# A change to a kernel

A Trainium2 kernel in raw Bass. Each change is traced through the code before it is run; then its result is given, and at the end why.

## The inputs

From the reference program:

~~~python
D_MODEL = 1024
BATCH = 1
SEQ = 512
DEPTH = 1
DEC_BATCH = 1
DEC_SEQ = 64
PAST_LEN = 256
CHUNK = 64
QBLOCK = 128
HEAD_DIM = 64
A_HEADS = 8
A_KV_HEADS = 2
IDX_HEADS = 8
IDX_DIM = 64
B_HEADS = 4
TOPK_MAX = 256
D_FF = -(-8 * D_MODEL // (3 * 256)) * 256
ROPE_THETA = 10000.0
EPS = 1e-6
A_WIDTH = A_HEADS * HEAD_DIM
A_KV_WIDTH = A_KV_HEADS * HEAD_DIM
IDX_Q_WIDTH = IDX_HEADS * IDX_DIM
B_QK_WIDTH = B_HEADS * 2 * HEAD_DIM
B_V_WIDTH = B_HEADS * 2 * HEAD_DIM
IN_SPLITS = (A_WIDTH, A_KV_WIDTH, A_KV_WIDTH, IDX_Q_WIDTH, IDX_DIM, IDX_HEADS,
             B_QK_WIDTH, B_QK_WIDTH, B_V_WIDTH, D_MODEL, D_MODEL)
IN_COLS = sum(IN_SPLITS)
SPLIT_POINTS = tuple(sum(IN_SPLITS[:i + 1]) for i in range(len(IN_SPLITS) - 1))
IDX_SCALE = (IDX_HEADS * IDX_DIM) ** -0.5
ATTN_SCALE = HEAD_DIM ** -0.5
kernel_name = 'hybrid_dsa_diff_stream_encoder_step'
_drawn_inputs = setup_inputs
def setup_inputs(seed: int = 0) -> dict:
    key = jax.random.key(seed)
    ks = jax.random.split(key, 32)
    D = D_MODEL
    def nrm(k, shape, scale):
        return jax.random.normal(k, shape, jnp.float32) * scale
    return {
        'x_prompt': nrm(ks[0], (BATCH, SEQ, D), 1.0),
        'x_sample': nrm(ks[1], (DEC_BATCH, DEC_SEQ, D), 1.0),
        'cache_a_k': nrm(ks[2], (DEPTH, DEC_BATCH, PAST_LEN, A_KV_HEADS, HEAD_DIM), 1.0),
        'cache_a_v': nrm(ks[3], (DEPTH, DEC_BATCH, PAST_LEN, A_KV_HEADS, HEAD_DIM), 1.0),
        'cache_idx_k': nrm(ks[4], (DEPTH, DEC_BATCH, PAST_LEN, IDX_DIM), 1.0),
        'cache_b_k': nrm(ks[5], (DEPTH, DEC_BATCH, PAST_LEN, B_HEADS, 2, HEAD_DIM), 1.0),
        'cache_b_v': nrm(ks[6], (DEPTH, DEC_BATCH, PAST_LEN, B_HEADS, 2 * HEAD_DIM), 1.0),
        'c_prompt': nrm(ks[7], (BATCH, D), 1.0),
        'c_sample': nrm(ks[8], (DEC_BATCH, D), 1.0),
        'w_ada': nrm(ks[9], (DEPTH, D, 6 * D), 0.5 * D ** -0.5),
        'b_ada': nrm(ks[10], (DEPTH, 6 * D), 0.02),
        'g_pre_mix': 1.0 + nrm(ks[11], (DEPTH, D), 0.05),
        'g_post_mix': 1.0 + nrm(ks[12], (DEPTH, D), 0.05),
        'g_pre_ffn': 1.0 + nrm(ks[13], (DEPTH, D), 0.05),
        'g_post_ffn': 1.0 + nrm(ks[14], (DEPTH, D), 0.05),
        'w_in': nrm(ks[15], (DEPTH, D, IN_COLS), D ** -0.5),
        'lam_q1': nrm(ks[16], (DEPTH, HEAD_DIM), 0.1),
        'lam_k1': nrm(ks[17], (DEPTH, HEAD_DIM), 0.1),
        'lam_q2': nrm(ks[18], (DEPTH, HEAD_DIM), 0.1),
        'lam_k2': nrm(ks[19], (DEPTH, HEAD_DIM), 0.1),
        'w_o_a': nrm(ks[20], (DEPTH, A_WIDTH, D), A_WIDTH ** -0.5),
        'w_o_b': nrm(ks[21], (DEPTH, B_V_WIDTH, D), B_V_WIDTH ** -0.5),
        'w_out': nrm(ks[22], (DEPTH, D, D), D ** -0.5),
        'w_gate': nrm(ks[23], (DEPTH, D, D_FF), D ** -0.5),
        'w_up': nrm(ks[24], (DEPTH, D, D_FF), D ** -0.5),
        'w_down': nrm(ks[25], (DEPTH, D_FF, D), D_FF ** -0.5),
    }
def setup_inputs(seed=0):
    import zlib
    import numpy as np
    out = dict(_drawn_inputs(seed))
    spreads = {}
    factors = {'g_post_mix': 3.707, 'g_pre_ffn': 2.902, 'g_post_ffn': 3.882}
    for name, (base, spread) in spreads.items():
        noise = np.random.default_rng([zlib.crc32(name.encode()), seed]).standard_normal(out[name].shape)
        drawn = base * np.exp(spread * noise) if base else spread * noise
        out[name] = __import__('jax').numpy.asarray(drawn.astype(out[name].dtype))
    for name, factor in factors.items():
        out[name] = (out[name] * factor).astype(out[name].dtype)
    return out
~~~

## The kernel

This version passes the check below. Parts that the changes do not touch are left out, as marked.

~~~python
import math
from contextlib import ExitStack
import numpy as np
import concourse.bass as bass
from concourse import mybir
F32 = mybir.dt.float32
F32R = mybir.dt.float32r
ALU = mybir.AluOpType
ACT = mybir.ActivationFunctionType
AX = mybir.AxisListType
P = 128
D = 1024
# ... lines 13 to 15 left out
HALF = T // 2
# ... lines 17 to 20 left out
FC = FF // P
# ... lines 22 to 36 left out
N_STD = 4
N_PAIR = FC - N_STD // 2
HX = HALF + 2
QCOL = [0] + [NS + P * i for i in range(4)]
KCOL = [0] + [PAST + NS] * 4
NKEY = [PAST + NS, P, 2 * P, 3 * P, 4 * P]
# ... lines 43 to 46 left out
ROUNDS = [TOPK_S // 8, 0] + [TOPK_P // 8] * 3
MBOFF = [sum(NKEY[:i]) for i in range(5)]
NG = 8
NU = NG * 5
RING, RAW, RAW0 = 3, 3, 7
RAW_A = 6
RAW_V = 7
N_ADA0, N_ADA, QW = 16, 32, 256
ADA_SETS = [(0, 2, 8, 10), (4, 6, 12, 14)] + [tuple(8 * v + 2 * j for j in range(4)) for v in range(2, 6)]
GATES = [(name, d) for d in range(KC) for name in ("ga", "gb")]
FILL_B = [("qb", 1), *GATES[0:2], ("kb", 2), ("qb", 2), *GATES[2:4], ("kb", 3), ("qb", 3), *GATES[4:7],
          ("ka", 0), ("qa", 0), *GATES[7:9]]
FILL_A = [("qa", 1), GATES[9], ("qa", 2), GATES[10], ("qa", 3), *GATES[11:16]]
OT_ORDER = (4, 5, 6, 7, 0, 1, 2, 3)
OT_ACT = (4, 6)
N_FIRST = 2
def plan():
    ch = [("ki", 0)] + [("qi", j) for j in range(4)]
    ch += [("kb", 0), ("qb", 0), ("kb", 1)]
    ch += FILL_B + FILL_A
# ... lines 67 to 72 stand in the diff
T_MADE = ("T1", "T3", "T2", "T4")
CH = plan()
C_OUT = len(CH)
C_GU = C_OUT + KC
C_DN = C_GU + 2 * FC
AT = {c: i for i, c in enumerate(CH)}
ROPES = [c for c in CH if c[0] in ("ki", "qi", "kb", "qb", "ka", "qa")]
ROPE_AT = {c: i for i, c in enumerate(ROPES)}
KTILES = [c for c in ROPES if c[0][0] == "k"]
KT_AT = {c: i for i, c in enumerate(KTILES)}
N_KI = ROPE_AT[("qi", 3)] + 1
N_VEC = ROPE_AT[("qb", 0)] + 1
def slot(c):
    return (c - C_DN + 1) % RING
def raw_slot(c):
    return c % RAW
def schedule():
    s = []
    def project(c, values=()):
        s.extend([("part", AT[c], 0, KC)] * (AT[c] >= N_FIRST) + [("end", AT[c])] + [("vsplit", k) for k in values])
# ... lines 93 to 131 left out
    load = [sum(2.0 if CH[c] in KT_AT else 0.8 for c in split_in[u]) for u in range(20)]
# ... lines 133 to 184 left out
def build(nc, a, o):
    with ExitStack() as ctx:
# ... lines 187 to 236 left out
        off_l2 = h_off + 2 * KC * HX * 4
        xres = [sb(f"xres{h}", [P, KC, HALF], where=off_l2 + h * KC * HX * 4)[0] for h in range(2)]
# ... lines 239 to 307 left out
        for h in range(2):
            f_, n = sb(f"hf1_{h}", [P, KC, HX], F32, n)
# ... lines 310 to 314 left out
        rstd2, _ = sb("rstd2", [P, T], F32, A1)
# ... lines 316 to 325 left out
        off_b = [h_off, h_off + KC * HX * 4, off_l2, off_l2 + KC * HX * 4]
        hh2 = [sb(f"hh2_{h}", [P, KC, HX], F32R, off_b[h])[0] for h in range(2)]
        hl2 = [sb(f"hl2_{h}", [P, KC, HX], F32R, off_b[2 + h])[0] for h in range(2)]
        assert off_b[3] + KC * HX * 4 <= A0
        SLOT, TB, FT = 512 * 4, KH * HX * 4, T * 4
# ... lines 331 to 335 left out
        gbuf, n = sb("gbuf", [P, 3, HX], F32, own_hi_at(A0))
        assert n <= off_k0_lo
        vbuf, n = sb("vbuf", [P, 2, HX], F32, off_k0_lo + SLOT)
# ... lines 339 to 348 left out
        op_hi = [sb(f"op_hi{k}", [P, 512], F32R, off_op[k][0])[0] for k in range(N_PROD)]
        op_lo = [sb(f"op_lo{k}", [P, 512], F32R, off_op[k][1])[0] for k in range(N_PROD)]
        off_t = {"T2": (off_t2, off_ymo), "T1": (off_ymo + TB, off_ymo + 2 * TB), "T3": (off_t3, off_t3 + TB),
                 "T4": (off_whi, off_wlo)}
        t_h = {k: sb(k + "h", [P, KH, HX], F32R, off_t[k][0])[0] for k in T_ORDER}
        t_l = {k: sb(k + "l", [P, KH, HX], F32R, off_t[k][1])[0] for k in T_ORDER}
        t_f = {"T1": hf1[0][:, 0:KH, :], "T4": hf1[0][:, KH:KC, :], "T3": hf1[1][:, 0:KH, :], "T2": hf1[1][:, KH:KC, :]}
        gt, _ = sb("gt", [P, T], F32, off_cos)
        up, n = sb("up", [P, 2, HX], F32, off_sin)
# ... lines 358 to 386 left out
        pj4 = pb("pj", [P, 4, 512])
        pj = [pj4[:, 0:2, :], pj4[:, 2:4, :]]
        lg = pb("lg", [P, 2, 512])
        tb = pb("tb", [P, 512])
        pvb = pb("pvb", [P, 512])
        def sem(name):
            return ctx.enter_context(nc.semaphore(name))
# ... lines 394 to 425 left out
        ix_full, ix_relu, ix_acc = sem("ix_full"), sem("ix_relu"), sem("ix_acc")
        lam_dots, lam_exp = sem("lam_dots"), sem("lam_exp")
        lg_read = sem("lg_read")
        qk_ready, mx_ready, e_ready, p_ready = sem("qk_ready"), sem("mx_ready"), sem("e_ready"), sem("p_ready")
        tr_ready, pt_ready, pt_used, o_ready = (sem("tr_ready"), sem("pt_ready"), sem("pt_used"),
                                                sem("o_ready"))
        on_rms, on_ready, osq_ready = sem("on_rms"), sem("on_ready"), sem("osq_ready")
        ot_hi, ot_lo = sem("ot_hi"), sem("ot_lo")
        m_ready, m_hi, m_lo = sem("m_ready"), sem("m_hi"), sem("m_lo")
        ysq_ready, acc_ready, acc_zero = sem("ysq_ready"), sem("acc_ready"), sem("acc_zero")
        yr_ready = sem("yr_ready")
        last_full, last_out = sem("last_full"), sem("last_out")
        stat3_full, rms3_ready, yr3_ready, x2_ready = (sem("stat3_full"), sem("rms3_ready"), sem("yr3_ready"),
                                                       sem("x2_ready"))
        gg_ready = sem("gg_ready")
        f_ready, f_hi, f_lo = sem("f_ready"), sem("f_hi"), sem("f_lo")
        y7_full, stat_full, rms_ready, shift_ready = sem("y7_full"), sem("stat_full"), sem("rms_ready"), sem("shift_ready")
        sraw_in = [sem(f"sraw_in{i}") for i in range(4)]
        s_ready, st_hi, st_lo, st_full = sem("s_ready"), sem("st_hi"), sem("st_lo"), sem("st_full")
# ... lines 445 to 451 stand in the diff
        takers = []
        tile_of = {}
        def tile(who, *names):
            for name in names:
                tile_of[name] = len(takers)
            takers.append(who)
        tile("A", "stat0")
        for s in SCHED:
            if s[0] == "end":
                tile("A", s[1])
            elif s[0] == "v":
                tile("A", ("v", s[1]))
            elif s[0] == "otr":
                tile("A" if s[2] in OT_ACT else "D", ("otr", s[2]))
        for d in range(KC):
            tile("D", ("ob", d))
            tile("D", ("oa", d))
        T_OUT = len(takers)
        takers += ["A"] * KC
# ... lines 471 to 485 left out
        HALF_SPANS = (((1, 0, NS), (0, NS, HALF)), ((0, HALF, T),))
        COLS = (slice(0, HALF), slice(HALF, T))
        S_BANK = (pvb[:, 0:HALF], lg[:, 0, 0:HALF])
        def two(ap):
            return ap.rearrange("p (a b) -> p a b", a=2)
        def pj_view(n):
            return pj[n % 2][:, :, 0:HALF]
        def parts_of(c):
            return (own_hi[:, :], own_lo[:, :]) if c == C_GU + 1 else (whi[:, slot(c), :], wlo[:, slot(c), :])
        def lo_count(c):
            return c + 1
        def wait_lo(eng, c):
            eng.wait_ge(w_lo, lo_count(c))
        def wait_raw(eng, c):
            eng.wait_ge(raw_in[raw_slot(c)], 16 * (c // RAW + 1))
        def raw_of(c):
            return raw[:, raw_slot(c), :]
        def wait_down(eng, d, k):
            if d >= 0:
                if k == 0:
# ... lines 506 to 518 stand in the diff
        def operand_free(eng, i, k):
            if i:
                eng.wait_ge(st_full, made(i - 1, k))
            elif k == 0:
                eng.wait_ge(pj_full, full(T_OUT + KC - 1))
            elif k < 4:
                eng.wait_ge(stat_full, 4)
            else:
                eng.wait_ge(w_lo, lo_count(C_GU + N_STD - 1))
        def sraw_of(i, m, k):
            return sraw[:, 2 * (i % 2) + m, k * 512:(k + 1) * 512]
        def wait_sraw(eng, i, m):
            eng.wait_ge(sraw_in[2 * (i % 2) + m], 16 * (i // 2 + 1))
        def operand(eng, i, k):
            name = PRODUCTS[k][0]
            if name[0] == "A":
                m, kh = int(name[1]) - 1, int(name[2]) - 1
                wait_sraw(eng, i, m)
                return sraw_of(i, m, kh)
            j = SUMS.index(name)
            eng.wait_ge(s_ready, 4 * i + j + 1)
            return ssum[:, j, :]
# ... lines 541 to 553 left out
        def turns_of(eng, c, r):
# ... lines 555 to 557 left out
            eng.tensor_tensor(zc[:, :], z[:, :], cos[:, :], ALU.mult).then_inc(zc_ready, 1)
            eng.tensor_tensor(zs[:, :], zs[:, :], sin[:, :], ALU.mult).then_inc(zs_ready, 1)
# ... lines 560 to 566 left out
            eng.tensor_tensor(ro[:, r % 2, PAST:KEYS], zc[:, :], zs[:, :], ALU.add).then_inc(rope_o, 1)
# ... lines 568 to 601 left out
        def _(sp):
            def load(c):
# ... lines 604 to 606 left out
                if name is None:
                    src = a["w_s"][S_OUT + c - C_OUT]
                else:
                    src = a["w_s"][W_ROW[name]]
                sp.dma_start(raw[:, raw_slot(c), :], src).then_inc(raw_in[raw_slot(c)], 16)
# ... lines 612 to 682 left out
            for i in range(N_PAIR):
# ... lines 684 to 690 left out
            for d in range(KC):
                for k in range(2):
                    if d:
                        sp.wait_ge(d_lo, 2 * (d - 1) + k + 1)
                    else:
                        wait_pair_lo(sp, N_PAIR - 1)
                    sp.dma_start(rawd[:, k, :], a["w_d"][2 * d + k]).then_inc(down_in[k], 16)
            for h in range(2):
                for i in range(KC // 2):
                    sp.wait_ge(x2_ready, KC // 2 * h + i + 1)
                    for kc in (2 * i, 2 * i + 1):
                        sp.dma_start(o["yT"][kc][:, h * HALF:(h + 1) * HALF], x1[:, kc, h * HALF:(h + 1) * HALF])\
# ... lines 703 to 709 left out
        def _(act):
# ... lines 711 to 719 left out
            for dst, src in ((ident, "ident"), (bada, "bada"), (gains, "gains"), (lamv, "lamv"), (hmask, "hmask")):
                act.dma_start(dst[...], a[src]).then_inc(misc_in, 16)
# ... lines 722 to 724 left out
            def rows(n):
# ... lines 726 to 728 left out
                act.activation(row[:, :], lg[:, n % 2, 0:QW], ACT.Copy).then_inc(ada_sb, 1)
            def rms(tile, dst, n):
                act.wait_ge(pj_full, full(tile))
                act.wait_ge(consts, 3)
                act.activation(two(dst[:, :]), pj_view(tile), ACT.Sqrt, bias=eps[:, 0:1], scale=1.0 / D)\
# ... lines 734 to 774 left out
            def rope_evac(c):
# ... lines 776 to 781 left out
                act.activation(two(z[:, :]), pj_view(n), ACT.Copy)
                act.activation(two(zs[64:128, :]), pj_view(n)[0:64], ACT.Copy)
                act.activation(two(zs[0:64, :]), pj_view(n)[64:128], ACT.Copy).then_inc(pj_act, 1)
# ... lines 785 to 799 left out
            def gate_evac(name, d):
# ... lines 801 to 804 left out
                act.activation(two(gz[i % 2][:, :]), pj_view(n), ACT.Copy).then_inc(pj_act, 1)
# ... lines 806 to 826 left out
            for s in SCHED:
# ... lines 828 to 846 left out
                elif s[0] == "v":
# ... lines 848 to 850 left out
                    act.activation(two(vt[:, blk, :]), pj[tile_of[("v", t)] % 2][:, :, 0:VH], ACT.Copy)\
# ... lines 852 to 855 left out
                elif s[0] == "idx":
# ... lines 857 to 860 left out
                    act.activation(ee[:, 0, ix % 2, 0:NKEY[t]], lg[:, ix % 2, 0:NKEY[t]], ACT.Relu)\
                       .then_inc(ix_relu, 1)
                    ix += 1
                elif s[0] == "exp":
# ... lines 865 to 871 left out
                    for m in range(2):
                        src = lg[:, m, 0:NKEY[t]] if diff else ee[:, u % 3, m, 0:NKEY[t]]
                        ins = act.activation(ee[:, u % 3, m, 0:NKEY[t]], src, ACT.Exp, bias=nmx[:, u, m:m + 1],
# ... lines 875 to 904 left out
            def y_tile(n, d, sq):
                act.wait_ge(pj_full, full(n))
                act.activation(two(sq[:, d, :]), pj_view(n), ACT.Square).then_inc(ysq_ready, 1)
                gained(ymo[:, d, :], 0, n, d, 0)
                gained(ymo[:, d, :], 0, n, d, 1).then_inc(pj_act, 1)
            def gained(dst, norm, n, d, h):
                for w, c0, c1 in HALF_SPANS[h]:
                    ins = act.activation(dst[:, c0:c1], pj[n % 2][:, h, c0 - h * HALF:c1 - h * HALF], ACT.Copy,
# ... lines 913 to 919 left out
            def f_tile(n, d):
                act.wait_ge(pj_full, full(n))
                square_free(d)
                act.activation(two(sq2[d % 3][:, :]), pj_view(n), ACT.Square).then_inc(ysq_ready, 1)
# ... lines 924 to 926 left out
            def last_tile(n, d, h):
                act.wait_ge(last_full, h + 1)
                square_free(d)
                act.activation(sq2[d % 3][:, h * HALF:(h + 1) * HALF], pj[n % 2][:, h, 0:HALF], ACT.Square)\
# ... lines 931 to 933 left out
                act.activation(rms3[:, h * HALF:(h + 1) * HALF], pj[tile_of["stat3"] % 2][:, h, 0:HALF], ACT.Sqrt,
# ... lines 935 to 943 left out
            for h in range(2):
                for d in (KC - 2, KC - 1):
# ... lines 946 to 950 left out
                    act.activation(sq1[:, d, COLS[h]], pj[n % 2][:, h, 0:HALF], ACT.Square).then_inc(ysq_ready, 1)
# ... lines 952 to 957 left out
            act.activation(hf1[1][:, :, HALF:HALF + 2], ada[:, 3 * KC:4 * KC, :], ACT.Copy).then_inc(shift_ready, 1)
            act.wait_ge(pads, 1)
            def scaled(h, kc):
                act.wait_ge(x1_ready, h * KC // 2 + kc // 2 + 1)
                for w, c0, c1 in HALF_SPANS[h]:
                    ins = act.activation(hf1[h][:, kc, c0 - h * HALF:c1 - h * HALF], x1[:, kc, c0:c1], ACT.Copy,
# ... lines 964 to 983 left out
            def operand_hi(i, k):
                src = operand(act, i, k)
                operand_free(act, i, k)
                act.activation(op_hi[k][:, :], src, ACT.Copy).then_inc(st_hi, 1)
# ... lines 988 to 997 left out
            operand_hi(0, 0)
# ... lines 999 to 1001 left out
            def std_silu(t):
# ... lines 1003 to 1005 left out
                ins.then_inc(sg_ready, 1)
            operand_hi(0, 1)
            std_silu(0)
            operand_hi(0, 2)
            operand_hi(0, 3)
            t_split(0)
            operand_hi(0, 4)
            operand_hi(0, 5)
            t_split(1)
            operand_hi(0, 6)
# ... lines 1016 to 1018 left out
            def silu(i):
                act.wait_ge(gt_ready, i + 1)
                for w, c0, c1 in SPANS:
                    ins = act.activation(gt[:, c0:c1], gt[:, c0:c1], ACT.Silu, bias=gbuf[:, 2, HALF + w:HALF + w + 1])
                ins.then_inc(sg_ready, 1)
            def copy_p1(i):
                act.wait_ge(st_full, made(i, 0))
                if i:
                    act.wait_ge(c21_c22, i)
                act.activation(vbuf[:, 1, :], tb[:, 0:HX], ACT.Copy).then_inc(p1_out, 1)
            def hi_down(d, k):
                act.wait_ge(down_in[k], 16 * (d + 1))
                if d:
                    wait_down(act, d - 1, k)
                else:
                    wait_pair_lo(act, N_PAIR - 1)
                    act.wait_ge(st_full, made(N_PAIR - 1, k))
                act.activation(dhi[k][:, :], rawd[:, k, :], ACT.Copy).then_inc(d_hi, 1)
            def f_whole(t0, t1):
                for t in range(t0, t1):
                    act.wait_ge(f_ready, t + 1)
                    act.wait_ge(st_full, made(N_PAIR - 1, FH_AFTER[t]))
# ... lines 1041 to 1050 stand in the diff
            hi_down(0, 1)
            f_whole(4, 12)
            silu(N_PAIR - 1)
            f_whole(12, FC)
            act.activation(scratch[:, 0:1], eps[:, 0:1], ACT.Sqrt)
            act.wait_ge(gg_ready, 4)
            for d in range(KC - 1):
                hi_down(d + 1, 0)
                hi_down(d + 1, 1)
                f_tile(T_DN + d, d)
            for h in range(2):
                last_tile(T_DN + KC - 1, KC - 1, h)
        @block.gpsimd
        def _(pool):
            pool.memset(cf[:, :, :], 0.0).then_inc(consts, 1)
            pool.memset(ones[:, :], 1.0).then_inc(consts, 1)
            pool.memset(eps[:, :], EPS).then_inc(consts, 1)
            def lo(c):
                wait_raw(pool, c)
                pool.wait_ge(w_hi, c + 1)
# ... lines 1071 to 1075 left out
                pool.tensor_tensor(rest, raw_of(c), whole.bitcast(F32), ALU.subtract).then_inc(w_lo, 1)
# ... lines 1077 to 1092 left out
            for d in range(KC):
                pool.wait_ge(m_hi, d + 1)
                if d == KC // 2:
                    pool.wait_ge(g_out[1], 16 * KC)
                pool.tensor_tensor(ml[:, d, :], mt[:, :], mh[:, d, :].bitcast(F32), ALU.subtract).then_inc(m_lo, 1)
                lo(AT[("wo", d)] + RING)
            pool.memset(acc1[:, :], 0.0).then_inc(acc_zero, 1)
            pool.wait_ge(m_lo, KC)
            pool.memset(hf1[0][:, :, HALF:HX], 0.0).then_inc(pads, 1)
            pool.wait_ge(acc_zero, 1)
            def squares(n, d, acc, sq):
                pool.wait_ge(ysq_ready, n * (KC + 2) + d + 1)
                if d:
                    pool.wait_ge(acc_ready, (N_SUM0 if n else KC - 1) + d)
                pool.tensor_tensor(acc[:, :], acc[:, :], sq, ALU.add).then_inc(acc_ready, 1)
            def y_tile(d):
                if d < KC - 2:
                    squares(0, d, acc1, sq1[:, d, :])
            for d in range(KC):
                if d < KC - 1:
                    lo(C_OUT + d + RING)
                y_tile(d)
# ... lines 1115 to 1121 stand in the diff
                    pool.tensor_tensor(op_lo[k][:, :], src, op_hi[k][:, :].bitcast(F32), ALU.subtract).then_inc(st_lo, 1)
                if i == 0:
                    pool.memset(acc2[:, :], 0.0).then_inc(acc_zero, 1)
                    pool.wait_ge(acc_zero, 2)
            def lo_down(d, k):
                pool.wait_ge(down_in[k], 16 * (d + 1))
                pool.wait_ge(d_hi, 2 * d + k + 1)
                if d:
                    wait_down(pool, d - 1, k)
                else:
                    pool.wait_ge(st_full, made(N_PAIR - 1, 2 if k == 0 else 1))
                pool.tensor_tensor(dlo[k][:, :], rawd[:, k, :], dhi[k][:, :].bitcast(F32), ALU.subtract)\
                    .then_inc(d_lo, 1)
            lo_down(0, 0)
            lo_down(0, 1)
            for d in range(KC - 1):
                lo_down(d + 1, 0)
                lo_down(d + 1, 1)
                squares(1, d, acc2, sq2[d % 3][:, :])
        @block.vector
        def _(v):
# ... lines 1143 to 1148 left out
            def ada_columns(n):
# ... lines 1150 to 1152 left out
                for j0, j1 in runs:
                    g, m = ADA_SETS[n][j0], 2 * (j1 - j0)
                    ins = v.tensor_tensor(ada[:, g:g + m, :].rearrange("p (j b) c -> p j b c", b=2), got[:, j0:j1, :, 0:2],
                                          bada[:, g:g + m, :].rearrange("p (j b) c -> p j b c", b=2), ALU.add)
                ins.then_inc(ada_done, 1)
            def scale0(half):
                v.wait_ge(ada_done, half + 1)
                k0, k1 = 4 * half, 4 * half + 4
                for w in range(2):
                    v.scalar_tensor_tensor(out=gs[:, 0, k0:k1, w], in0=ada[:, KC + k0:KC + k1, w], scalar=1.0,
                                           in1=gains[:, 0, k0:k1], op0=ALU.add, op1=ALU.mult).then_inc(gs_ready, 1)
            def normalise(kc):
                v.tensor_tensor(xt[:, kc, :], xt[:, kc, :], rstd0[:, :], ALU.mult).then_inc(xn_ready, 1)
            v.wait_ge(sq_ready, 2)
            v.tensor_tensor(acc0[:, :], sq0[:, 0, :], sq0[:, 1, :], ALU.add).then_inc(acc_ready, 1)
            for kc in range(2, KC):
                v.wait_ge(sq_ready, kc + 1)
                v.wait_ge(acc_ready, kc - 1)
                v.tensor_tensor(acc0[:, :], acc0[:, :], sq0[:, kc, :], ALU.add).then_inc(acc_ready, 1)
            v.wait_ge(misc_in, 16 * 5)
            link(v.tensor_tensor(lamv[:, 0:2, :], lamv[:, 0:2, :], lamv[:, 2:4, :], ALU.mult))
            v.tensor_reduce(lam[:, 0:2], lamv[:, 0:2, :], AX.X, ALU.add).then_inc(lam_dots, 1)
# ... lines 1175 to 1181 left out
            def gain_scale(n, sc):
                for w in range(2):
                    v.scalar_tensor_tensor(out=gs[:, n, :, w], in0=ada[:, sc:sc + KC, w], scalar=1.0,
                                           in1=gains[:, 2 * n, :], op0=ALU.add, op1=ALU.mult).then_inc(mod_ready, 1)
            def modulated_lo(n, hf, hi_, lo_, kc):
                v.wait_ge(h_hi, n * KC + kc + 1)
                v.tensor_tensor(lo_[:, kc, :], hf, hi_[:, kc, :].bitcast(F32), ALU.subtract).then_inc(h_lo, 1)
            def lo_h0(kc):
                modulated_lo(0, hf0[:, kc % 3, :], hh, hl, kc)
            def modulate0(kc):
# ... lines 1192 to 1195 left out
                for w, c0, c1 in SPANS:
                    ins = v.tensor_scalar(hf0[:, kc % 3, c0:c1], xt[:, kc, c0:c1], gs[:, 0, kc, w:w + 1], ada[:, kc, w:w + 1],
                                          ALU.mult, ALU.add)
# ... lines 1199 to 1215 left out
            def v_lo(k):
                v.wait_ge(rawv_in[k % RAW_V], 16 * (k // RAW_V + 1))
                v.wait_ge(wv_hi, k + 1)
                v.tensor_tensor(wv_l[:, k, :], rawv[:, k % RAW_V, :], wv_h[:, k, :].bitcast(F32), ALU.subtract)\
                 .then_inc(wv_lo, 1)
            v.wait_ge(lam_exp, 1)
            link(v.tensor_tensor(lam[:, 2:3], lam[:, 0:1], lam[:, 1:2], ALU.subtract))
            link(v.tensor_scalar(lam[:, 2:3], lam[:, 2:3], -1.0, -LAM_INIT, ALU.mult, ALU.add))
# ... lines 1224 to 1229 left out
            def rope_lo_part(c):
# ... lines 1231 to 1233 left out
                if name in KT_AT:
                    dst = kz_of(name)
                    for m in range(2):
                        ins = v.scalar_tensor_tensor(out=dst[:, 1, m, :], in0=ro[:, r % 2, :], scalar=hmask[:, m:m + 1],
                                                     in1=dst[:, 0, m, :].bitcast(F32), op0=ALU.mult, op1=ALU.subtract)
                    ins.then_inc(rope_lo, 1)
                else:
                    qh, ql = q_of(name)
                    v.scalar_tensor_tensor(out=ql, in0=ro[:, r % 2, PAST:KEYS], scalar=q_scale(name), in1=qh.bitcast(F32),
                                           op0=ALU.mult, op1=ALU.subtract).then_inc(rope_lo, 1)
# ... lines 1244 to 1249 left out
            for s in SCHED:
# ... lines 1251 to 1265 left out
                elif s[0] == "osplit":
                    for i in range(s[1], s[2]):
                        kc = OT_ORDER[i]
                        v.wait_ge(ot_hi, i + 1)
                        v.tensor_tensor(otl[:, kc, :], oT[:, kc, :], oth[:, kc, :].bitcast(F32), ALU.subtract).then_inc(ot_lo, 1)
                elif s[0] == "v":
                    t = s[1]
                    v.wait_ge(pj_act, taken(tile_of[("v", t)], "A"))
                    link(v.tensor_scalar(wis[:, t, :], vt[:, 2 if t == 0 else 2 + t, VW:VWI], IDX_SCALE, None, ALU.mult))
                elif s[0] == "idx":
# ... lines 1276 to 1279 left out
                    if h == 0:
                        v.tensor_scalar(m, r, wis[:, t, 0:1], None, ALU.mult).then_inc(ix_acc, 1)
                    else:
                        v.wait_ge(ix_acc, ix)
                        v.scalar_tensor_tensor(out=m, in0=r, scalar=wis[:, t, h:h + 1], in1=m, op0=ALU.mult,
                                               op1=ALU.add).then_inc(ix_acc, 1)
# ... lines 1286 to 1291 left out
                elif s[0] == "topk":
# ... lines 1293 to 1296 left out
                    if r == ROUNDS[t] - 1:
                        link(v.tensor_scalar(m, m, (OUT_OF_REACH + TAKEN) / 2, FAR, ALU.is_gt, ALU.mult))
                elif s[0] == "qk":
# ... lines 1300 to 1303 left out
                    if diff:
                        if t:
                            link(v.memset(lg[0:64, :, n - 64:n], FAR))
                        v.tensor_reduce(nmx[:, u, :], lg[:, :, 0:n], AX.X, ALU.min).then_inc(mx_ready, 1)
                    else:
                        v.wait_ge(tr_ready, sets_before(u - 2))
                        m_ = mb[:, MBOFF[t]:MBOFF[t] + n]
                        for m in range(2):
                            ins = v.tensor_tensor_reduce(out=ee[:, u % 3, m, 0:n], in0=lg[:, m, 0:n], in1=m_, scale=1.0,
                                                         scalar=FAR, op0=ALU.add, op1=ALU.min,
                                                         accum_out=nmx[:, u, m:m + 1])
                            ins.then_inc(mx_ready if m else lg_read, 1)
                elif s[0] == "comb":
# ... lines 1317 to 1322 left out
                    if diff:
                        link(v.tensor_scalar(nlr[:, u:u + 1], esum[:, u, 0:1], lam[:, 2:3], rsum[:, u, 1:2], ALU.mult,
                                             ALU.mult))
                        ins = v.scalar_tensor_tensor(out=e0, in0=e1_, scalar=nlr[:, u:u + 1], in1=e0, op0=ALU.mult,
                                                     op1=ALU.add)
# ... lines 1328 to 1334 left out
                elif s[0] == "pv":
# ... lines 1336 to 1338 left out
                    if diff:
                        if u == 0:
                            v.wait_ge(ix_full, 32)
                        v.tensor_scalar(ob[:, u, :], pvb[:, 0:P], rsum[:, u, 0:1], None, ALU.mult).then_inc(o_ready, 1)
                    else:
                        if u == 20:
                            v.wait_ge(pj_full, full(tile_of[("otr", 7)]))
                        for m in range(2):
                            ins = v.tensor_scalar(ob[:, u - 20, m * HD:m * HD + HD], pvb[:, m * P + m * HD:m * P + m * HD + HD],
                                                  rsum[:, u, m:m + 1], None, ALU.mult)
                        ins.then_inc(o_ready, 1)
                elif s[0] == "bscale":
                    v.wait_ge(on_rms, 1)
                    link(v.reciprocal(orms[:, :], orms[:, :]))
                    link(v.tensor_scalar(orms[:, :], orms[:, :], 1.0 - LAM_INIT, None, ALU.mult))
                    for h in range(4):
                        for t in range(5):
                            n = 5 * h + t
                            ins = v.tensor_scalar(ob[:, n, :], ob[:, n, :], orms[:, n:n + 1], None, ALU.mult)
                        ins.then_inc(on_ready, 1)
            def gain_gate(n, gt):
                for w in range(2):
                    v.tensor_tensor(gg[:, n, :, w], ada[:, gt * KC:gt * KC + KC, w], gains[:, 2 * n + 1, :],
                                    ALU.mult).then_inc(gg_ready, 1)
# ... lines 1363 to 1371 left out
            for d in range(KC):
# ... lines 1373 to 1378 left out
                v.tensor_tensor(two(gb), pj_view(n), two(gb), ALU.mult).then_inc(pj_dve, 1)
                v.wait_ge(pj_full, full(n + 1))
                v.tensor_tensor(two(ga), pj_view(n + 1), two(ga), ALU.mult).then_inc(pj_dve, 1)
# ... lines 1382 to 1385 left out
                v.tensor_tensor(mt[:, :], ga, gb, ALU.add).then_inc(m_ready, 1)
            for n in range(3, 5):
                ada_ends(n)
            def product(h, i):
                r2 = rstd1[:, COLS[h]].unsqueeze(1).to_broadcast([P, 2, HALF])
                y2 = ymo[:, 2 * i:2 * i + 2, COLS[h]]
                v.tensor_tensor(y2, y2, r2, ALU.mult).then_inc(yr_ready, 1)
            def residual(h, i):
                v.wait_ge(yr_ready, h * KC // 2 + i + 1)
                v.tensor_tensor(x1[:, 2 * i:2 * i + 2, COLS[h]], ymo[:, 2 * i:2 * i + 2, COLS[h]],
                                xres[h][:, 2 * i:2 * i + 2, :], ALU.add).then_inc(x1_ready, 1)
# ... lines 1397 to 1400 left out
            def weight_sum(i, j):
                a11, a12, a21, a22 = (sraw_of(i, m, k) for m in range(2) for k in range(2))
                x, y, op = ((a21, a22, ALU.add), (ssum[:, 0, :], a11, ALU.subtract), (a11, a21, ALU.subtract),
                            (a12, ssum[:, 1, :], ALU.subtract))[j]
                if j == 0:
                    wait_sraw(v, i, 1)
                elif j == 1:
                    wait_sraw(v, i, 0)
                    v.wait_ge(s_ready, 4 * i + 1)
                elif j == 3:
                    v.wait_ge(s_ready, 4 * i + 2)
                if i:
                    wait_operand_lo(v, i - 1, [name for name, _ in PRODUCTS].index(SUMS[j]))
                v.tensor_tensor(ssum[:, j, :], x, y, op).then_inc(s_ready, 1)
# ... lines 1415 to 1420 left out
            for h in range(2):
# ... lines 1422 to 1440 left out
                else:
                    for j in range(3):
                        half_lo(h, 5 + j)
                        weight_sum(0, j)
            def first_half(h):
                g, u = pj[T_GU % 2], pj[(T_GU + 1) % 2]
                if h == 0:
                    v.wait_ge(first_full, 1)
                    v.tensor_tensor(sg[:, COLS[0]], g[:, 0, 0:HALF], rstd2[:, COLS[0]], ALU.mult).then_inc(first_out, 1)
                    v.tensor_tensor(ft[:, COLS[0]], u[:, 0, 0:HALF], rstd2[:, COLS[0]], ALU.mult).then_inc(first_out, 1)
                else:
                    v.wait_ge(pj_full, full(T_GU + 1))
                    v.tensor_tensor(sg[:, COLS[1]], g[:, 1, 0:HALF], rstd2[:, COLS[1]], ALU.mult)
                    v.tensor_copy(shift_g[:, :], g[:, 1, HALF:HALF + 2]).then_inc(pj_dve, 1)
                    v.tensor_tensor(ft[:, COLS[1]], u[:, 1, 0:HALF], rstd2[:, COLS[1]], ALU.mult)
                    v.tensor_copy(shift_u[:, :], u[:, 1, HALF:HALF + 2]).then_inc(pj_dve, 1)
            def t_make(k):
# ... lines 1458 to 1467 left out
                v.tensor_tensor(t_f[T_MADE[k]], x, y, ALU.subtract).then_inc(t_ready, 1)
            def t_rest(k):
                name = T_ORDER[k]
                v.wait_ge(t_hi, k + 1)
                v.tensor_tensor(t_l[name][:, :, :], t_f[name], t_h[name][:, :, :].bitcast(F32), ALU.subtract).then_inc(t_lo, 1)
            def f_made(t, gate_, up_):
                v.wait_ge(sg_ready, t + 1)
                if t < 2:
                    parts = [(fx[t][:, c0:c1], up_[:, c0:c1], gate_[:, c0:c1], shift_u[:, w:w + 1]) for w, c0, c1 in SPANS]
                else:
                    parts = [(fx[t][:, 0:NS], up_[:, 0, 0:NS], gate_[:, 0:NS], up_[:, 1, HALF + 1:HX]),
                             (fx[t][:, NS:HALF], up_[:, 0, NS:HALF], gate_[:, NS:HALF], up_[:, 1, HALF:HALF + 1]),
                             (fx[t][:, HALF:T], up_[:, 1, 0:HALF], gate_[:, HALF:T], up_[:, 1, HALF:HALF + 1])]
                for to, x, y, shift in parts:
                    ins = v.scalar_tensor_tensor(out=to, in0=x, scalar=shift, in1=y, op0=ALU.add, op1=ALU.mult)
                ins.then_inc(f_ready, 1)
            inverse(rstd2, 1, 0)
            first_half(0)
            t_make(0)
            t_make(1)
            inverse(rstd2, 1, 1)
            first_half(1)
            t_make(2)
# ... lines 1491 to 1511 stand in the diff
            def rest_of_f(t0, t1):
# ... lines 1513 to 1537 stand in the diff
                v.wait_ge(st_full, made(i, 5))
# ... lines 1539 to 1559 stand in the diff
            for h in range(2):
                c0, c1 = h * HALF, (h + 1) * HALF
                v.wait_ge(rms3_ready, h + 1)
                v.reciprocal(rstd3[:, c0:c1], rms3[:, c0:c1]).then_inc(rstd_ready, 1)
                v.wait_ge(rstd_ready, 6 + h)
                v.wait_ge(last_out, h + 1)
                r2 = rstd3[:, c0:c1].unsqueeze(1).to_broadcast([P, 2, HALF])
                pairs = KC // 2
                for i in range(pairs + 1):
                    if i < pairs:
                        y2 = ymix[i][:, :, c0:c1]
                        v.tensor_tensor(y2, y2, r2, ALU.mult).then_inc(yr3_ready, 1)
                    if i:
                        y2, x2 = ymix[i - 1][:, :, c0:c1], x1[:, 2 * i - 2:2 * i, c0:c1]
                        v.wait_ge(yr3_ready, pairs * h + i)
                        v.tensor_tensor(x2, y2, x2, ALU.add).then_inc(x2_ready, 1)
        @block.tensor
        def _(pe):
            mm = pe.matmul
            def ada_chunk(k):
# ... lines 1580 to 1592 left out
                for j in range(4):
                    ins = mm(lg[32 * j:32 * j + 32, n % 2, 0:QW], cf[:, kc, :], w[:, j * QW:(j + 1) * QW], start=(kc == 0),
# ... lines 1595 to 1603 left out
            def stat(tile, blocks_, waits):
                pj_free(pe, tile)
                for i, x in enumerate(blocks_):
                    pe.wait_ge(*waits[i])
                    for h in range(2):
                        ins = mm(pj[tile % 2][:, h, 0:HALF], ones[:, :], x[:, h * HALF:(h + 1) * HALF], start=(i == 0),
                                 stop=(i == len(blocks_) - 1))
                ins.then_inc(pj_full, 1)
            def blocks(c, tile, kcs, xh, xl, first, last):
                for kc in kcs:
                    b = kc * P
                    for w, x in ((whi, xh), (whi, xl), (wlo, xh)):
                        for h in range(2):
                            ins = mm(pj[tile % 2][:, h, 0:HALF], w[:, slot(c), b:b + P], x[:, kc, h * HALF:(h + 1) * HALF],
# ... lines 1618 to 1620 left out
            def half_blocks(c, tile, kc, xh, xl, h, n=HALF):
# ... lines 1622 to 1656 left out
            def outputs(src, dst):
                tile = tile_of[("otr", dst)]
                pj_free(pe, tile)
                if dst >= 4:
                    pe.wait_ge(on_ready, src + 1)
                else:
                    pe.wait_ge(o_ready, 20 + 5 * (src + 1))
                for t in range(5):
                    to = pj[tile % 2][:, 0, P * (t - 1):P * t] if t else pj[tile % 2][:, 1, 0:P]
                    ins = pe.transpose(to, ob[:, 5 * src + 4 - t, :], ident[:, :])
# ... lines 1667 to 1669 left out
            for s in SCHED:
# ... lines 1671 to 1696 left out
                elif s[0] == "idx":
# ... lines 1698 to 1703 left out
                    logits(pe, lg[:, ix % 2, 0:NMOV[t]], qi_h[:, j, :], qi_l[:, j, :], ki, m, t).then_inc(ix_full, 1)
                    ix += 1
                elif s[0] == "qk":
# ... lines 1707 to 1715 left out
                    for m in range(2):
                        if m and u:
                            pe.wait_ge(e_ready if unit(u - 1)[2] else mx_ready, u)
                        ins = logits(pe, lg[:, m, 0:NMOV[t]], qt[:, 0, :], qt[:, 1, :], kt, m, t)
# ... lines 1720 to 1807 left out
            def gu_half(q, kc, h):
                return half_blocks(C_GU + q, T_GU + q, kc, hh2[h][:, kc, 0:HALF + 2 * h], hl2[h][:, kc, 0:HALF + 2 * h], h, HALF + 2 * h)
# ... lines 1810 to 1836 left out
            def product(i, k):
                wait_operand_lo(pe, i, k)
                bank = (tb, lg[:, 0, :], lg[:, 1, :], pj4[:, 1, :], pj4[:, 2, :], pj4[:, 0, :], pvb)[k]
                if i:
                    pe.wait_ge((p1_out, u2_c11, u2_c11, c21_c22, u4_u3, c21_c22, c12_out)[k], i)
# ... lines 1842 to 1848 left out
                for b in range(KH):
                    for j, (w, x) in enumerate(((op_hi, 0), (op_hi, 1), (op_lo, 0))):
                        ins = mm(bank[:, 0:HX], w[k][:, b * P:(b + 1) * P], moving[name][x][:, b, :],
                                 start=(b == 0 and j == 0), stop=(b == KH - 1 and j == 2))
                ins.then_inc(st_full, 1)
            for i in range(N_PAIR):
                for k in range(N_PROD):
                    product(i, k)
            pe.wait_ge(c21_c22, N_PAIR)
            def down_block(tile, k, b, h):
                kc = BLK_DOWN * k + b
                for w, x in ((dhi, fh), (dhi, fl), (dlo, fh)):
                    ins = mm(pj[tile % 2][:, h, 0:HALF], w[k][:, b * P:(b + 1) * P], x[kc][:, h * HALF:(h + 1) * HALF],
                             start=(kc == 0 and w is dhi and x is fh), stop=(kc == FC - 1 and w is dlo))
                return ins
            def stat3(h):
                for i, (x, sem_, n) in enumerate(((acc2[:, :], acc_ready, N_SUM0 + KC - 1),
                                                  (sq2[(KC - 1) % 3][:, :], ysq_ready, 2 * KC + 2 + h))):
                    pe.wait_ge(sem_, n)
                    ins = mm(pj[tile_of["stat3"] % 2][:, h, 0:HALF], ones[:, :], x[:, h * HALF:(h + 1) * HALF],
                             start=(i == 0), stop=(i == 1))
                ins.then_inc(stat3_full, 1)
            for d in range(KC - 1):
                tile = T_DN + d
                pj_free(pe, tile)
                for k in range(2):
                    pe.wait_ge(d_lo, 2 * d + k + 1)
                    for b in range(BLK_DOWN):
# ... lines 1877 to 1879 left out
                        for w, x in ((dhi, fh), (dhi, fl), (dlo, fh)):
                            for h in range(2):
                                ins = mm(pj[tile % 2][:, h, 0:HALF], w[k][:, b * P:(b + 1) * P],
                                         x[kc][:, h * HALF:(h + 1) * HALF],
# ... lines 1884 to 1920 left out
W_ROW = {name: i for i, (name, _) in enumerate(IN_CHUNKS)}
S_WO = len(IN_CHUNKS)
W_ROW.update({("wo", d): S_WO + d for d in range(KC)})
S_OUT = S_WO + KC
# ... lines 1925 to 1994 left out
~~~

## The check

Each version is built for the chip and then run in the instruction-level simulator with its race detector on. The run must end, and the outputs must be finite and agree with the reference within bounds. A version can fail by a data race, a semaphore race, a deadlock, NaN or inf, wrong values, a read of memory that it has not written, or a refusal by the build. The simulator fills memory that was never written with NaN and refuses most reads of bytes that still belong to an earlier tile.

## Change 1, to the kernel above

~~~diff
--- before.py
+++ after.py
@@ -67,6 +67,7 @@
     ch += [("wo", d) for d in range(KC)]
     return ch
 PRODUCTS = (("A11", "B11"), ("S2", "T2"), ("A12", "B21"), ("S1", "T1"), ("S3", "T3"), ("A22", "T4"), ("S4", "B22"))
+POOL_LO = (3, 4, 5)
 SUMS = ("S1", "S2", "S3", "S4")
 N_PROD = len(PRODUCTS)
 T_ORDER = ("T2", "T1", "T3", "T4")
@@ -445,7 +446,7 @@
         t_ready, t_hi, t_lo, pads = sem("t_ready"), sem("t_hi"), sem("t_lo"), sem("pads")
         p1_out, u2_c11, u4_u3, c21_c22, c12_out = sem("p1_out"), sem("u2_c11"), sem("u4_u3"), sem("c21_c22"), sem("c12_out")
         up_ready, gt_ready = sem("up_ready"), sem("gt_ready")
-        s4_lo = sem("s4_lo")
+        vec_lo = sem("vec_lo")
         d_hi, d_lo = sem("d_hi"), sem("d_lo")
         first_full, first_out, sg_ready = sem("first_full"), sem("first_out"), sem("sg_ready")
         SCHED = schedule()
@@ -506,13 +507,13 @@
                     eng.wait_ge(down_used, d + 1)
                 else:
                     eng.wait_ge(pj_full, full(T_DN + d))
+        def lows(by_pool, i, k):
+            return sum((n == 0 or m in POOL_LO) == by_pool for n in range(i + 1) for m in range(N_PROD if n < i else k + 1))
         def wait_operand_lo(eng, i, k):
-            if k == N_PROD - 1:
-                eng.wait_ge(s4_lo, i + 1)
-            else:
-                eng.wait_ge(st_lo, (N_PROD - 1) * i + k + 1)
+            by_pool = i == 0 or k in POOL_LO
+            eng.wait_ge(st_lo if by_pool else vec_lo, lows(by_pool, i, k))
         def wait_pair_lo(eng, i):
-            wait_operand_lo(eng, i, N_PROD - 2)
+            wait_operand_lo(eng, i, POOL_LO[-1])
             wait_operand_lo(eng, i, N_PROD - 1)
         def made(i, k):
             return N_PROD * i + k + 1
@@ -1041,10 +1042,14 @@
                     act.activation(fh[t][:, :], fx[t][:, :], ACT.Copy).then_inc(f_hi, 1)
             for i in range(N_PAIR):
                 if i:
-                    silu(i - 1)
+                    operand_hi(i, N_PROD - 1)
                 copy_p1(i)
                 if i + 1 < N_PAIR:
-                    for k in range(N_PROD):
+                    operand_hi(i + 1, 0)
+                if i:
+                    silu(i - 1)
+                if i + 1 < N_PAIR:
+                    for k in range(1, N_PROD - 1):
                         operand_hi(i + 1, k)
             hi_down(0, 0)
             f_whole(0, 4)
@@ -1115,7 +1120,9 @@
             lo(C_OUT + KC - 1 + RING)
             lo(C_GU + N_STD - 1)
             for i in range(N_PAIR):
-                for k in range(N_PROD - 1):
+                if i:
+                    pool.wait_ge(st_full, made(i - 1, 5))
+                for k in POOL_LO if i else range(N_PROD):
                     src = operand(pool, i, k)
                     pool.wait_ge(st_hi, made(i, k))
                     operand_free(pool, i, k)
@@ -1491,21 +1498,21 @@
             weight_sum(0, 3)
             v.wait_ge(pj_dve, taken(T_GU + 1, "D"))
             f_made(0, sg, ft)
+            t_rest(0)
             t_make(3)
-            t_rest(0)
+            t_rest(1)
             n = T_GU + 2
             v.wait_ge(pj_full, full(n))
             v.wait_ge(f_ready, 1)
             v.tensor_tensor(two(sg[:, :]), pj_view(n), two(rstd2[:, :]), ALU.mult)
             v.tensor_copy(shift_g[:, :], pj[n % 2][:, 1, HALF:HX]).then_inc(pj_dve, 1)
-            t_rest(1)
+            t_rest(2)
             v.wait_ge(pj_full, full(n + 1))
             v.tensor_tensor(two(ft[:, :]), pj_view(n + 1), two(rstd2[:, :]), ALU.mult)
             v.tensor_copy(shift_u[:, :], pj[(n + 1) % 2][:, 1, HALF:HX]).then_inc(pj_dve, 1)
-            t_rest(2)
+            t_rest(3)
             weight_sum(1, 0)
             weight_sum(1, 1)
-            t_rest(3)
             v.wait_ge(pj_dve, taken(T_GU + 3, "D"))
             f_made(1, sg, ft)
             v.wait_ge(f_ready, 2)
@@ -1513,25 +1520,18 @@
                 for t in range(t0, t1):
                     v.wait_ge(f_hi, t + 1)
                     v.tensor_tensor(fl[t][:, :], fx[t][:, :], fh[t][:, :].bitcast(F32), ALU.subtract).then_inc(f_lo, 1)
-            def gate_up(i):
+            def operand_rest(i, k):
+                src = operand(v, i, k)
+                v.wait_ge(st_hi, made(i, k))
+                operand_free(v, i, k)
+                v.tensor_tensor(op_lo[k][:, :], src, op_hi[k][:, :].bitcast(F32), ALU.subtract).then_inc(vec_lo, 1)
+            def combine(i):
+                p1 = vbuf[:, 1, :].unsqueeze(1).to_broadcast([P, 2, HX])
+                u3 = p1
                 u2 = gbuf[:, 0, :].unsqueeze(1).to_broadcast([P, 2, HX])
                 v.wait_ge(p1_out, i + 1)
                 v.wait_ge(st_full, made(i, 2))
-                v.wait_ge(sg_ready, i + 2)
-                v.tensor_tensor(gbuf[:, 0:2, :], vbuf[:, 1, :].unsqueeze(1).to_broadcast([P, 2, HX]), lg[:, :, 0:HX],
-                                ALU.add).then_inc(u2_c11, 1)
-                src = operand(v, i, N_PROD - 1)
-                v.wait_ge(st_hi, made(i, N_PROD - 1))
-                operand_free(v, i, N_PROD - 1)
-                v.tensor_tensor(op_lo[N_PROD - 1][:, :], src, op_hi[N_PROD - 1][:, :].bitcast(F32), ALU.subtract)\
-                 .then_inc(s4_lo, 1)
-                if i:
-                    f_made(i + 1, gt, up)
-                if i < N_PAIR - 1:
-                    weight_sum(i + 1, 2)
-                    weight_sum(i + 1, 3)
-                else:
-                    rest_of_f(0, 6)
+                v.tensor_tensor(gbuf[:, 0:2, :], p1, lg[:, :, 0:HX], ALU.add).then_inc(u2_c11, 1)
                 v.wait_ge(st_full, made(i, 4))
                 v.wait_ge(u2_c11, i + 1)
                 v.tensor_tensor(vbuf[:, :, :], u2, pj4[:, 1:3, 0:HX], ALU.add).then_inc(u4_u3, 1)
@@ -1539,21 +1539,36 @@
                 v.wait_ge(u4_u3, i + 1)
                 if i:
                     v.wait_ge(f_ready, i + 2)
-                v.tensor_tensor(up[:, :, :], vbuf[:, 1, :].unsqueeze(1).to_broadcast([P, 2, HX]), pj4[:, 0:2, 0:HX],
-                                ALU.add).then_inc(c21_c22, 1)
-                v.wait_ge(c21_c22, i + 1)
-                v.tensor_tensor(up[:, :, 0:HALF], up[:, :, 0:HALF], two(rstd2[:, :]), ALU.mult).then_inc(up_ready, 1)
+                v.tensor_tensor(up[:, :, :], u3, pj4[:, 0:2, 0:HX], ALU.add).then_inc(c21_c22, 1)
                 v.wait_ge(st_full, made(i, 6))
+                v.wait_ge(sg_ready, i + 2)
                 v.tensor_tensor(gbuf[:, 2, :], vbuf[:, 0, :], pvb[:, 0:HX], ALU.add).then_inc(c12_out, 1)
                 v.wait_ge(c12_out, i + 1)
                 v.tensor_tensor(two(gt[:, :]), gbuf[:, 1:3, 0:HALF], two(rstd2[:, :]), ALU.mult).then_inc(gt_ready, 1)
-                v.wait_ge(up_ready, i + 1)
-                if i + 2 < N_PAIR:
-                    weight_sum(i + 2, 0)
-                    weight_sum(i + 2, 1)
+                v.wait_ge(c21_c22, i + 1)
+                v.tensor_tensor(up[:, :, 0:HALF], up[:, :, 0:HALF], two(rstd2[:, :]), ALU.mult).then_inc(up_ready, 1)
             for i in range(N_PAIR):
-                gate_up(i)
-            rest_of_f(6, 12)
+                more = i + 1 < N_PAIR
+                if i:
+                    combine(i - 1)
+                    operand_rest(i, N_PROD - 1)
+                if more and i:
+                    weight_sum(i + 1, 0)
+                    weight_sum(i + 1, 1)
+                if more:
+                    operand_rest(i + 1, 0)
+                if i:
+                    v.wait_ge(up_ready, i)
+                    f_made(i + 1, gt, up)
+                if more:
+                    operand_rest(i + 1, 1)
+                    weight_sum(i + 1, 2)
+                    weight_sum(i + 1, 3)
+                    operand_rest(i + 1, 2)
+            rest_of_f(0, 8)
+            combine(N_PAIR - 1)
+            rest_of_f(8, 12)
+            v.wait_ge(up_ready, N_PAIR)
             f_made(FC - 1, gt, up)
             rest_of_f(12, FC)
             v.wait_ge(pj_act, taken(T_DN + KC - 2, "A"))
~~~

### Trace

1. Hunks in order.
- `POOL_LO = (3, 4, 5)` is a new constant.
- `s4_lo` becomes `vec_lo`, so the semaphore count is unchanged.
- `lows` is new, and `wait_operand_lo` and `wait_pair_lo` choose between `st_lo` and `vec_lo`.
- ScalarE pair loop: `operand_hi(i, 6)` moves to the next trip, `operand_hi(i + 1, 0)` goes ahead of `silu(i - 1)`, and k = 1..5 follow.
- GpSimd makes k = 0..6 for pair 0, then only 3, 4, 5, after `st_full >= made(i - 1, 5)`.
- VectorE start: each `t_rest` moves earlier, and `t_rest(0)` precedes `t_make(3)`.
- VectorE loop: `gate_up` becomes `operand_rest` and `combine`, and the loop is skewed by one pair. It touches `op_lo`, `ssum`, `gbuf`, `vbuf`, `up`, `gt`, `lg`, `pj4` and `pvb`.
- Tail: `rest_of_f(0, 8)`, `combine(19)`, `rest_of_f(8, 12)`, `f_made(21)`. D_FF is 2816, so FC = 22 and N_PAIR = 20.

2. Do the low-part counts name the right instruction? GpSimd emits (0,0)..(0,6), giving `st_lo` 1..7, then (1,3),(1,4),(1,5) = 8, 9, 10, and (2,3) = 11. `lows(True, 1, 3)` is 7 + 1 = 8, which agrees. VectorE trip 0 emits (1,0),(1,1),(1,2) = 1, 2, 3. Trip 1 emits (1,6) = 4, then (2,0) = 5. `lows(False, 1, 6)` = 4 and `lows(False, 2, 0)` = 5. The last is (19,6) = 76, and `lows(False, 19, 6)` = 19 * 4 = 76. Each semaphore has one incrementing queue, in ascending order, so the counts are exact.

3. Do the `st_hi` counts keep their order? ScalarE order is (0,0..6), then `operand_hi(1,0)`, (1,1..5), and in trip 1 (1,6), then (2,0). That is product order, so `made(i, k)` still names the right copy.

4. Can `op_hi[k]` or `op_lo[k]` be overwritten under a matmul? Both writers call `operand_free(eng, i, k)`, which for i > 0 is `st_full >= made(i - 1, k)`. Product (i-1,k) had to pass `wait_operand_lo`, so the subtraction had finished reading `op_hi` too. Nothing is left open here.

5. Can `ssum` be replaced too early? `weight_sum(i + 1, j)` waits for the low part of the same sum in pair i. For S1 that is `st_lo` of (i,3), and for S3 that of (i,4), both GpSimd. For i > 0, for S2 it is `vec_lo` of (i,1), and for S4 of (i,6). (i,1) was issued in trip i-1, and (i,6) by `operand_rest(i, N_PROD - 1)` ahead of the sums, so VectorE does not wait on its own future. The low part waits for `st_hi`, which covers ScalarE's read. Numbers: `weight_sum(2, 0)` wants `st_lo >= 8`, `weight_sum(2, 2)` wants 9, and `weight_sum(2, 3)` wants `vec_lo >= 4`. `s_ready` rises in the order 4i + j + 1, with 5 and 6 before the loop and 7 and 8 in trip 0.

6. Is raw weight storage released safely? `wait_pair_lo` waits for (i,5) and (i,6). The first covers GpSimd's products. The second covers VectorE's 0, 1, 2, 6, and the sums that precede it. For pair 0 the pair of counts is `st_lo` 6 and 7. The SP lines that use it for the `sraw` loads are left out.

7. Is there a cycle in the first trips? VectorE trip 0 needs `st_hi` 8, 9, 10. ScalarE passes `copy_p1(0)` on `st_full >= 1`, then (1,0), (1,1) with `s_ready >= 6`, and (1,2), each freed by pair 0's products. Those take GpSimd's lows, which depend on nothing in VectorE's loop. ScalarE (1,4) wants `s_ready >= 7`, given by `weight_sum(1, 2)` in trip 0, which needs only `st_lo >= 5`.
Trip 1: `combine(0)` wants `p1_out >= 1`, `st_full` up to 7 and `sg_ready >= 2`, all available. `copy_p1(1)` wants `st_full >= 8` and `c21_c22 >= 1`. Product (1,0) has `vec_lo >= 1` and `p1_out >= 1`. Then `operand_hi(2,0)` frees `operand_rest(2,0)`, and `silu(0)` has `gt_ready >= 1`, giving `sg_ready` 3 for `f_made(2)`. `operand_hi(2,1)` wants `s_ready >= 10`, already issued in trip 1. No cycle.

8. A middle trip, i = 10: `combine(9)` needs product (9,6), whose low was made in VectorE's trip 9. Product (9,1) wants `u2_c11 >= 9`, from `combine(8)`, also in trip 9. GpSimd's new wait for (10,3) is `made(9, 5)`, which `combine(9)` has passed already. The extra wait therefore cannot close a loop with `weight_sum(11, 0)`.

9. Are `gbuf`, `gt`, `up` and `vbuf` safe with the moved waits? `sg_ready` now comes after the write of `gbuf[:, 0:2, :]`. `silu` reads only `gt` and `gbuf[:, 2, HALF + w...]`, so that earlier write is disjoint. `gbuf[:, 2, :]` and `gt` are written after `sg_ready >= i + 2`, which is `silu(i - 1)`. `up` is written after `f_ready >= i + 2`, which is `f_made(i + 1)`. `u3 = p1` is the same view of `vbuf[:, 1, :]`, read after `u4_u3`, and `copy_p1(i + 1)` waits for `c21_c22 >= i + 1`. Before `f_made`, `up_ready >= i` has been waited for, and `sg_ready` covers `gt`.

10. PSUM banks: `combine` reads `lg` after product 2, `pj4[:, 1:3]` after 4, `pj4[:, 0:2]` after 5, and `pvb` after 6. The next writers wait `u2_c11`, `c21_c22`, `u4_u3`, `c12_out`, and `tb` waits `p1_out`. The PSUM page makes a shared bank and quadrant a hardware error, and these waits separate every pair. Each addition has one PSUM input, which the page permits.

11. The `t_rest` moves: does `t_rest(0)` need `t_make(3)`? It waits `t_hi >= 1`, the split of T2, and `T_MADE` puts T2 third, already made by `t_make(2)`. `t_split(0)` follows `std_silu(0)`, which `f_made(0)` has already waited for. `t_rest(0)` reads `t_f["T2"]` and writes its own low buffer. `t_rest(3)` comes after `t_make(3)` and after both second-chunk evacuations. The bodies of `t_split` and `t_make`, and `off_t3`, are left out, so whether `t_rest(2)` overlays bytes still streaming is not visible.

12. The tail: `rest_of_f(0, 8)` needs `f_hi >= 8`. ScalarE reaches it through `hi_down(0, 0)`, `hi_down(0, 1)` and products of pair 19, which need `combine(18)` only. It does not wait for `silu(19)`, which comes after `f_whole(4, 12)`. So `combine(19)` may follow. `f_made(21)` waits `up_ready >= 20` and `sg_ready >= 22`. `fl[6]` and `fl[7]` are now written earlier, ordered by `f_hi`, whose copy waited `made(19, FH_AFTER[t])`. The placement of `fl` is left out.

13. Operand legality: the new VectorE subtractions have two SBUF inputs from partition 0 and an SBUF output, and the VectorE page's quadrant hazard does not arise.

14. Weighing: no printed line gives a fault. The riskiest new access is VectorE's `op_lo[k]` write for k = 0, 1, 2 under the split counters, closed by `operand_free(v, i, k)` and the matching `lows`. Residual doubt rests on unseen placements of `fl` and the T buffers. The forecast is that the version passes.

Verdict before the run: it passes the check (chance of passing: 79 in 100).

### Result

The version passed the check. It also gave the right result on a Trainium2 chip.

## Why change 1 passed

A near version failed with a data race:

~~~text
RaceCondition: Single-core race (core 0)
READ(ssum_149) without proper synchronization with prior op WRITE(ssum_149) which is DVE instruction #687, but this READ is only synchronized with DVE instructions through #681.
Prior Instruction I-4702 : DVE TensorTensor wait:S[vec_lo]>=4 out=[dt.float32@ssum_149_set+1536:[[2048, 128], [1, 512]]] in=[dt.float32@sraw_146_set+512:[[4096, 128], [1, 512]], dt.float32@ssum_149_set+512:[[2048, 128], [1, 512]]] op=AluOpType.subtract  update:S[s_ready]++1
[cut]
~~~

From that version to this one:

~~~diff
--- before.py
+++ after.py
@@ -1528,4 +1528,5 @@
             def combine(i):
                 p1 = vbuf[:, 1, :].unsqueeze(1).to_broadcast([P, 2, HX])
+                u3 = p1
                 u2 = gbuf[:, 0, :].unsqueeze(1).to_broadcast([P, 2, HX])
                 v.wait_ge(p1_out, i + 1)
@@ -1539,5 +1540,5 @@
                 if i:
                     v.wait_ge(f_ready, i + 2)
-                v.tensor_tensor(up[:, :, :], p1, pj4[:, 0:2, 0:HX], ALU.add).then_inc(c21_c22, 1)
+                v.tensor_tensor(up[:, :, :], u3, pj4[:, 0:2, 0:HX], ALU.add).then_inc(c21_c22, 1)
                 v.wait_ge(st_full, made(i, 6))
                 v.wait_ge(sg_ready, i + 2)
@@ -1551,4 +1552,5 @@
                 if i:
                     combine(i - 1)
+                    operand_rest(i, N_PROD - 1)
                 if more and i:
                     weight_sum(i + 1, 0)
@@ -1564,6 +1566,4 @@
                     weight_sum(i + 1, 3)
                     operand_rest(i + 1, 2)
-                if i:
-                    operand_rest(i, N_PROD - 1)
             rest_of_f(0, 8)
             combine(N_PAIR - 1)
~~~

The easiest place to break is slot 3 of `ssum`. `weight_sum(i + 1, 3)` overwrites S4 after `wait_operand_lo(v, i, 6)`, which for i > 0 is only a count on `vec_lo`. The rule comes from the code: `lows` assumes that VectorE raises `vec_lo` in product order. `operand_rest(i, N_PROD - 1)`, placed right after `combine(i - 1)`, keeps that: (1,0), (1,1), (1,2) give 1 to 3, (1,6) gives 4, and (2,0) gives 5. So `vec_lo` 4 means that the old S4 has been read.

The near version issued that call last in the trip. There (2,0) was the fourth increment, so the wait for 4 passed while (1,6) was still to come. The message prints that writer, I-4702: `wait:S[vec_lo]>=4`, output at `ssum_149_set+1536`, which is slot 3, a `subtract` of `sraw` and slot 1, thus `weight_sum(2, 3)`. The unsynchronised read is likely VectorE's own `operand_rest(1, 6)`: it waits only for `s_ready` 8, whereas this write raises it to 12. The message does not name the reader. ScalarE's copy of (1,6) is the less likely reader, since (2,0) waits for `st_hi` 15 and that copy raises it to 14. By that issue order the late subtraction would use pair 2's S4; the values were not run.

The trace in hindsight. The forecast was right. Steps 2 and 5 decided it. Step 2 counted "(1,6) = 4, then (2,0) = 5", and step 5 used the position of `operand_rest(i, N_PROD - 1)` ahead of the sums, although it raised it as a question of VectorE waiting on its own future, not of a count met by the wrong increment. The final step named `op_lo[k]` as the riskiest access; the split counters it cited are the right mechanism, while the near version broke at `ssum`.



Steps 11 and 12 rested on left-out placements of the T buffers and `fl`; the passing run settles those doubts for the simulator, and the right result on the chip agrees for that run.

To carry over. When low-part subtractions are split between queues with counted semaphores, list each semaphore's increments in issue order and check that every awaited number belongs to the intended product, above all before a buffer such as `ssum` is overwritten.
